# A change to a kernel

A Trainium2 kernel in Tile for eight cores. Each change is traced through the code before it is run; then its result is given, and at the end why.

## The inputs

From the reference program:

~~~python
D_MODEL = 1024
BATCH = 1
SEQ = 1024
DEPTH = 1
GRID_W = 64
CTX_LEN = 256
N_Q_HEADS = 8
N_KV_HEADS = 2
HEAD_DIM = 64
GROUP = N_Q_HEADS // N_KV_HEADS
ATTN_DIM = N_Q_HEADS * HEAD_DIM
KV_DIM = N_KV_HEADS * HEAD_DIM
CONV_DIM = D_MODEL - ATTN_DIM
MIX_DIM = ATTN_DIM + CONV_DIM
CONV_K = 3
OFF_K = ATTN_DIM
OFF_V = OFF_K + KV_DIM
OFF_B = OFF_V + KV_DIM
OFF_C = OFF_B + CONV_DIM
OFF_U = OFF_C + CONV_DIM
MIX_IN_DIM = OFF_U + CONV_DIM
D_FF = 2816
N_MOD = 9
ROPE_THETA = 10000.0
Q_BLOCK = 128
ATTN_SCALE = HEAD_DIM ** -0.5
EPS = 1e-6
kernel_name = "hybrid_dit_attn_shortconv_macaron"
_drawn_inputs = setup_float32
def setup_float32(seed: int = 0) -> dict:
    key = jax.random.key(0)
    ks = jax.random.split(key, 24)
    f32 = jnp.float32
    nrm = lambda k, shape, s: jax.random.normal(k, shape, f32) * s
    gain = lambda k, shape: 1.0 + 0.05 * jax.random.normal(k, shape, f32)
    return {
        "x": nrm(ks[0], (BATCH, SEQ, D_MODEL), 1.0),
        "c": nrm(ks[1], (BATCH, D_MODEL), 1.0),
        "ctx": nrm(ks[2], (BATCH, CTX_LEN, D_MODEL), 1.0),
        "c_ctx": nrm(ks[3], (D_MODEL,), 1.0),
        "w_ada": nrm(ks[4], (DEPTH, D_MODEL, N_MOD * D_MODEL), 0.5 * D_MODEL ** -0.5),
        "b_ada": nrm(ks[5], (DEPTH, N_MOD * D_MODEL), 0.02),
        "norm_ffn1": gain(ks[6], (DEPTH, D_MODEL)),
        "w_ffn1_in": nrm(ks[7], (DEPTH, D_MODEL, 2 * D_FF), D_MODEL ** -0.5),
        "w_ffn1_out": nrm(ks[8], (DEPTH, D_FF, D_MODEL), D_FF ** -0.5),
        "norm_mix": gain(ks[9], (DEPTH, D_MODEL)),
        "w_mix_in": nrm(ks[10], (DEPTH, D_MODEL, MIX_IN_DIM), D_MODEL ** -0.5),
        "q_norm": gain(ks[11], (DEPTH, HEAD_DIM)),
        "k_norm": gain(ks[12], (DEPTH, HEAD_DIM)),
        "conv_w": nrm(ks[13], (DEPTH, CONV_K, CONV_DIM), CONV_K ** -0.5),
        "attn_out_norm": gain(ks[14], (DEPTH, ATTN_DIM)),
        "conv_out_norm": gain(ks[15], (DEPTH, CONV_DIM)),
        "w_mix_out": nrm(ks[16], (DEPTH, MIX_DIM, D_MODEL), MIX_DIM ** -0.5),
        "norm_ffn2": gain(ks[17], (DEPTH, D_MODEL)),
        "w_ffn2_in": nrm(ks[18], (DEPTH, D_MODEL, 2 * D_FF), D_MODEL ** -0.5),
        "w_ffn2_out": nrm(ks[19], (DEPTH, D_FF, D_MODEL), D_FF ** -0.5),
        "final_norm": gain(ks[20], (D_MODEL,)),
    }
def setup_float32(seed=0):
    import zlib
    import numpy as np
    out = dict(_drawn_inputs(seed))
    spreads = {}
    factors = {'ctx': 3.343,
     'norm_ffn1': 7.09,
     'norm_mix': 3.115,
     'q_norm': 8.0,
     'k_norm': 8.0,
     'attn_out_norm': 26.546,
     'conv_out_norm': 24.854,
     'norm_ffn2': 7.902}
    for name, (base, spread) in spreads.items():
        noise = np.random.default_rng([zlib.crc32(name.encode()), seed]).standard_normal(out[name].shape)
        drawn = base * np.exp(spread * noise) if base else spread * noise
        out[name] = __import__('jax').numpy.asarray(drawn.astype(out[name].dtype))
    for name, factor in factors.items():
        out[name] = (out[name] * factor).astype(out[name].dtype)
    return out
def setup_inputs():
    return {k: jnp.asarray(v).astype(jnp.bfloat16) for k, v in setup_float32(0).items()}
~~~

## The kernel

This version passes the check below. Parts that the changes do not touch are left out, as marked.

~~~python
import numpy as np
import ml_dtypes
from concourse import mybir, bass
from concourse.libnrt import (
    PhysicalAddress,
    get_dma_mask_from_physical,
    logical_to_physical_core_id,
)
BF = mybir.dt.bfloat16
F16 = mybir.dt.float16
F32 = mybir.dt.float32
AF = mybir.ActivationFunctionType
ALU = mybir.AluOpType
AX = mybir.AxisListType.X
POOL = mybir.EngineType.Pool
EPS = 1e-6
IB = [(0, 2), (2, 5), (5, 8), (8, 11)]
SEND_AFTER = {3: (0, 4), 7: (4, 8), 9: (8, 10), 10: (10, 11)}
def input_shard_spec():
    return {"x": (None, ("core_a", "core_b"), None), "ctx": (None, ("core_a", "core_b"), None)}
def _tables():
    eye = np.eye(128, dtype=np.float32)
# ... lines 23 to 35 left out
    ang = np.concatenate(
        [(tok // 64).astype(np.float32)[:, None] * inv, (tok % 64).astype(np.float32)[:, None] * inv], 1
    )
    d = (np.arange(128) % 64) // 2
    cs = np.stack([np.cos(ang)[:, d].T, np.sin(ang)[:, d].T], 1).astype(np.float32)
    return tbf, np.ascontiguousarray(cs)
def kernel(tc, ins, outs):
    nc = tc.nc
    V, S, P, T = nc.vector, nc.scalar, nc.gpsimd, nc.tensor
    G = [list(range(8))]
# ... lines 46 to 55 left out
    ORDERED = {mybir.EngineType.PE, mybir.EngineType.Activation, mybir.EngineType.DVE}
# ... lines 57 to 74 left out
    ):
        def ps(dt=F32, tag="ps"):
            return pp.tile([128, 512 if dt == F32 else 1024], dt, name=tag, tag=tag, bufs=6 if tag == "ps" else 2)
        bulks = []
        def load(out, in_, depth=3):
            d = nc.sync.dma_start(out=out, in_=in_)
            if len(bulks) >= depth:
                tc.add_manual_dep(
                    d.ins, bulks[-depth].ins.name,
                    mybir.DependencyInfo(mybir.DependencyClass.Sync, mybir.DependencyReason.DATA),
                    reason="pace",
                )
            bulks.append(d)
            return d
        adaA = cp.tile([128, 8, 4], F32, name="adaA")
        adaB = cp.tile([128, 8, 14], F32, name="adaB")
        recv1 = cp.tile([128, 11, 160], F16, name="recv1")
        KV = cp.tile([128, 3, 8, 160], F16, name="KV")
        KAB, KA, KB, vall = KV[:, 0:2], KV[:, 0], KV[:, 1], KV[:, 2]
        edges = cp.tile([128, 10, 8], F16, name="edges")
# ... lines 95 to 97 left out
        warm = cp.tile([128, 512], F16, name="warm", tag="gu")
# ... lines 99 to 104 left out
        ct = cp.tile([16, 128], BF, name="ct")
        nc.sync.dma_start(out=ct[0:8], in_=ins["c"].rearrange("o (t p) -> (o t) p", p=128))
        nc.sync.dma_start(out=ct[8:16], in_=ins["c_ctx"].rearrange("(t p) -> t p", p=128))
        cbf = cp.tile([128, 480], BF, name="cbf")
        S.dma_start(out=cbf[:], in_=dbf[:, :])
        idb, blk = cbf[:, 0:128], cbf[:, 256:384]
        xeo = cp.tile([128, 2, 1024], BF, name="xeo", tag="wgc")
        xce = cp.tile([64, 1024], BF, name="xce", tag="xc")
        xd, cd = ins["x"][0], ins["ctx"][0]
        S.dma_start(out=xeo[:, 0], in_=xd[0:128, :])
        S.dma_start(out=xeo[:, 1], in_=xd[128:256, :])
        prm0 = cp.tile([24, 128], BF, name="prm0")
        S.dma_start(out=prm0[0:16], in_=ins["b_ada"][:, 0:2048].rearrange("o (t p) -> (o t) p", p=128))
        S.dma_start(out=prm0[16:24], in_=ins["norm_ffn1"].rearrange("o (t p) -> (o t) p", p=128))
        c16 = cp.tile([128, 256], F16, name="c16")
        V.tensor_copy(c16[:], cbf[:, 0:256])
        idf, perm = c16[:, 0:128], c16[:, 128:256]
        sel16 = cp.tile([64, 64], F16, name="sel16")
        V.tensor_copy(sel16[:], cbf[0:64, bass.ds(jv * 32 + 384, 64)])
        selb = cp.tile([64, 32], BF, name="selb")
        V.tensor_copy(selb[:], cbf[0:64, bass.ds(jv * 32 + 384, 32)])
        prm = cp.tile([94, 128], BF, name="prm")
        def pin(inst, other, sync):
            tc.add_manual_dep(
                inst.ins, other.ins.name,
                mybir.DependencyInfo(
                    mybir.DependencyClass.Sync if sync else mybir.DependencyClass.NoSync, mybir.DependencyReason.DATA
                ),
                reason="order",
            )
            return inst
        def load_prm(behind):
            def ld(**kw):
                pin(P.dma_start(**kw), behind, True)
# ... lines 139 to 151 left out
        wA = cp.tile([128, 8, 256], BF, name="wA", tag="wkv")
        load(wA[:], wada[:, :, bass.ds(pid * 256, 256)])
        nc.sync.dma_start(out=xce[:], in_=cd[:, :])
        def batch(todo, depth):
            def go(lo, hi, behind=None):
                for o, i in todo[lo:hi]:
                    d = load(o, i, depth)
                    if behind is not None:
                        pin(d, behind, True)
                        behind = None
            return go
        def load_win(w, depth):
            wv = w[0].rearrange("(k p) (h s n) -> p k h s n", p=128, h=2, s=2)
            tiles, todo = [], []
            for b, (a, e) in enumerate(IB):
                wt = cp.tile([128, 8, 2, (e - a) * 128], BF, name=f"win{b}", tag=f"win{b}")
# ... lines 168 to 175 left out
        def load_wout(w, depth):
            wv = w[0].rearrange("(s k p) n -> p s k n", p=128, s=2)
            tiles, todo = {}, []
            for ch in range(2):
                for half in range(2):
                    wt = cp.tile([128, 11, 512], BF, name=f"wo{half}{ch}", tag=f"wo{half}{ch}")
# ... lines 182 to 188 left out
        def load_wout_cols(w, depth):
            wv = w[0].rearrange("(s k p) n -> p s k n", p=128, s=2)
            tiles, todo = [], []
            for half in range(2):
                wt = cp.tile([128, 11, 512], BF, name=f"wc{half}", tag=f"wo{half}0")
                for a, e in ((0, 3), (3, 6), (6, 9), (9, 11)):
                    todo.append((wt[:, a:e, :], wv[:, bass.ds(jo if half else j, 1), a:e, bass.ds(j * 512, 512)]))
                tiles.append(wt)
            return tiles, batch(todo, depth)
        win1, go1 = load_win(ins["w_ffn1_in"], 3)
        go1(0, 2)
        csx = cp.tile([128, 2, 128], F32, name="csx", tag="csx")
        onesb = cp.tile([128, 128], BF, name="onesb")
        V.memset(onesb[:], 1.0)
        onesh = cp.tile([128, 128], F16, name="onesh")
        V.memset(onesh[:], 1.0)
        c1 = cp.tile([128, 1], F32, name="c1")
        V.memset(c1[:], 1.0)
        ceps = cp.tile([128, 1], F32, name="ceps")
        V.memset(ceps[:], EPS)
        def rsq(out, in_, scale):
            S.activation(out, in_, AF.Ln, bias=ceps[0:out.shape[0]], scale=scale)
            S.activation(out, out, AF.Exp, scale=-0.5)
        def warmup(n):
            pw = ps()
            for _ in range(n):
                T.matmul(pw[:], warm[:, 0:128], warm[:], start=True, stop=True)
# ... lines 216 to 219 left out
        ) as cc:
            sems = list(cc.sems)
            def bcast(dst, src, pat):
                sem = sems.pop(0)
                inc = cc.remote_dma_broadcast_einops(dst, src, remote_sem=sem, repeat=pat)
                cc.wait_inc(sem, inc, acquire=[dst])
            def pair_send(*moves):
                sem = sems.pop(0)
                for rank, rid, pnc, mask in arms(128, lambda r: r ^ 1):
                    for dst, src in moves:
                        if callable(src):
                            src = src(rank)
                        cc.remote_dma(dst, src, remote_sem=sem, pid=pnc, routing_id=rid, dma_engine_mask=mask)
                cc.wait_inc(sem, 16 * len(moves), acquire=[d for d, _ in moves])
            m = cp.tile([128, 72, 2], F32, name="m")
            def addb(lo, hi, src, b):
                V.tensor_tensor(
                    out=m[:, lo:hi, :], in0=src, in1=b.unsqueeze(2).to_broadcast([128, hi - lo, 2]), op=ALU.add,
                )
            def gains(chunk, norm, nm):
                g = cp.tile([128, 8, 2], F32, name=nm)
                V.scalar_tensor_tensor(
                    out=g[:], in0=m[:, chunk * 8:chunk * 8 + 8, :], scalar=1.0,
                    in1=norm.unsqueeze(2).to_broadcast([128, 8, 2]), op0=ALU.add, op1=ALU.mult,
                )
                return g
            xsel = cp.tile([128, 1024], BF, name="xsel", tag="xo")
            hbuf = cp.tile([128, 2816], F16, name="h", tag="h")
            h = hbuf[:, 0:2560].rearrange("p (t a c) -> p t a c", t=8, a=2)
            with tc.manual_schedule(engines=ORDERED):
# ... lines 250 to 252 left out
                se = cp.tile([128, 16], F32, name="se")
                S.activation(se[:], pc[:, 0:16], AF.Exp, scale=-1.0)
                V.tensor_scalar(se[:], se[:], 1e30, 1e30, op0=ALU.min, op1=ALU.min)
                ss = cp.tile([128, 2], F32, name="ss")
                ssc = cp.tile([64, 1], F32, name="ssc")
                j1 = wk.tile([128, 1024], F16, name="j1", tag="junk", bufs=1)
                j2 = wk.tile([128, 1024], F16, name="j2", tag="sg")
                S.activation(j1[:], xeo[:, 0], AF.Square, accum_out=ss[:, 0:1])
                V.scalar_tensor_tensor(out=j2[:], in0=xeo[:, 1], scalar=1.0, in1=xeo[:, 1], op0=ALU.mult, op1=ALU.mult, accum_out=ss[:, 1:2])
                S.activation(se[:], se[:], AF.Ln, bias=c1[:])
                S.activation(se[:], se[:], AF.Exp, scale=-1.0)
                sc = cp.tile([128, 16], F16, name="sc")
                V.tensor_tensor(out=sc[:], in0=se[:], in1=pc[:, 0:16], op=ALU.mult)
# ... lines 266 to 268 left out
                def normal(nm, jj):
                    xh = cp.tile([128, 1024], F16, name="xn" + nm, tag="xn" + nm)
                    V.tensor_scalar(xh[:].unsqueeze(1), xeo[:, bass.ds(jj, 1)], ss[:, bass.ds(jj, 1)], None, op0=ALU.mult)
                    xn.append(xh)
                normal("o", jv)
                S.activation(j1[0:64], xce[:], AF.Square, accum_out=ssc[:])
                rsq(ssc[:], ssc[:], 1.0 / 1024)
                warmup(8)
# ... lines 277 to 280 left out
                sA = cp.tile([128, 4], F32, name="sA")
# ... lines 282 to 286 left out
                pr0 = cp.tile([128, 24], F32, name="pr0")
# ... lines 288 to 302 left out
                xh = cp.tile([64, 1024], F16, name="xnc", tag="xnc")
                V.tensor_scalar(xh[:], xce[:], ssc[:], None, op0=ALU.mult)
                xn.append(xh)
                for t in range(8):
                    T.matmul(pcs[t // 4][:, t % 4 * 64:t % 4 * 64 + 64], xn[2][:, t * 128:t * 128 + 128], sel16[:], start=True, stop=True)
                warmup(2)
                EV = "x0 c0 x1 c1 c2 c3 x4 x5", "x2 x3 c4 c5 x6 c6 x7 c7"
                for step in range(8):
                    for eng in range(2):
# ... lines 312 to 319 left out
                        if eng == 0:
                            hv = V.tensor_scalar(dst, src, gs1[:, t, v:v + 1], m[:, t, v:v + 1], op0=ALU.mult, op1=ALU.add)
                        else:
                            S.activation(dst, src, AF.Identity, bias=m[:, t, v:v + 1], scale=gs1[:, t, v:v + 1])
            pin(V.tensor_copy(xsel[:].unsqueeze(1), xeo[:, bass.ds(jv, 1)]), hv, False)
            load_prm(hv)
            wB0 = cp.tile([128, 8, 512], BF, name="wB0", tag="wgb")
            wB1 = cp.tile([128, 8, 512], BF, name="wB1", tag="wu")
# ... lines 328 to 333 left out
            for nm, c0, n in (("wkv", 512, 256), ("wq", 0, 512), ("wgc", 1280, 512), ("wu", 1792, 512), ("wgb", 768, 512)):
                wt = cp.tile([128, 8, n], BF, name=nm + "t", tag=nm)
# ... lines 336 to 340 left out
            wmot = cp.tile([128, 8, 1024], BF, name="wmot", tag="wmo")
            wma, wmc = wmot[:, 0:4], wmot[:, 4:8]
            wcv = wmo[512:1024].rearrange("(t p) n -> p t n", p=128)
            def load_wmot():
                load(wmot[:, 4:6], wcv[:, 0:2])
                load(wmot[:, 6:8], wcv[:, 2:4])
                for hh in range(2):
                    load(wmot[hh * 64:hh * 64 + 64, 0:4], wmo[hh * 256:hh * 256 + 256].rearrange("(t d) n -> d t n", d=64))
            def gated(g, u, n, hid_out, nb=1):
                e = wk.tile([128, 320], F32, name="sg", tag="sg")
                S.activation(e[:, 0:n], g[:, 0:n], AF.Exp, scale=-1.0)
                V.tensor_scalar(e[:, 0:n], e[:, 0:n], 1e30, 1e30, op0=ALU.min, op1=ALU.min)
                S.activation(e[:, 0:n], e[:, 0:n], AF.Ln, bias=c1[:])
                S.activation(e[:, 0:n], e[:, 0:n], AF.Exp, scale=-1.0)
                V.tensor_tensor(out=e[:, 0:n], in0=e[:, 0:n], in1=g[:, 0:n], op=ALU.mult)
                pat = "p (a b c) -> p a b c" if nb > 1 else "p (a c) -> p a c"
                kw = {"a": 2, "b": nb} if nb > 1 else {"a": 2}
                return V.tensor_tensor(
                    out=hid_out, in0=e[:, 0:n].rearrange(pat, **kw), in1=u[:, 0:n].rearrange(pat, **kw), op=ALU.mult,
                )
            sB = cp.tile([128, 14], F32, name="sB")
            xT = cp.tile([128, 8, 160], BF, name="xT", tag="xT")
            def ada_rest():
                pb_ = ps(tag="acc")
                for i in range(7):
                    w_, c0 = (wB0, i * 128) if i < 4 else (wB1, (i - 4) * 128)
                    for k in range(8):
                        T.matmul(pb_[:, 2 * i:2 * i + 2], w_[:, k, c0:c0 + 128], scv[:, k, :], start=(k == 0), stop=(k == 7))
                V.tensor_copy(sB[:], pb_[:, 0:14])
                bcast(adaB[:], sB[:], "R p f -> S p R f")
            def x_transposed():
                pb, pbc = ps(BF, "acc"), ps(tag="acc")
                for t in range(8):
                    T.transpose(pb[:, t * 128:t * 128 + 128], xsel[:, t * 128:t * 128 + 128], idb)
                    T.matmul(pbc[:, t * 32:t * 32 + 32], xce[:, t * 128:t * 128 + 128], selb[:], start=True, stop=True)
                V.tensor_copy(xT[:, :, 0:128], pb[:].rearrange("p (t c) -> p t c", t=8))
                V.tensor_copy(xT[:, :, 128:160], pbc[:, 0:256].rearrange("p (t c) -> p t c", t=8))
            hid = cp.tile([128, 2, 11, 160], F16, name="hid", tag="hid")
# ... lines 379 to 396 left out
            pr = cp.tile([128, 94], F32, name="pr")
# ... lines 398 to 401 left out
            gate1 = cp.tile([128, 8, 2], F32, name="gate1")
            V.tensor_scalar(gate1[:], m[:, 16:24, :], 0.5, None, op0=ALU.mult)
            gq, gk = pr[:, 92:93], pr[:, 93:94]
            cosq = cp.tile([128, 128], F16, name="cosq")
            sinq = cp.tile([128, 128], F16, name="sinq")
            gq8 = cp.tile([128, 1], F32, name="gq8")
            V.tensor_scalar(gq8[:], gq, 0.125, None, op0=ALU.mult)
            V.tensor_scalar(cosq[:], csx[:, 0, :], gq8[:], None, op0=ALU.mult)
            pin(V.tensor_copy(sinq[:], csx[:, 1, :]), glast, False)
            cosk = cp.tile([128, 160], F16, name="cosk")
            sink = cp.tile([128, 160], F16, name="sink")
            V.memset(cosk[:], 1.0)
            V.memset(sink[:], 0.0)
            pin(V.tensor_copy(cosk[:, 0:128], csx[:, 0, :]), glast, False)
            V.tensor_scalar(cosk[:], cosk[:], gk, None, op0=ALU.mult)
            pin(V.tensor_copy(sink[:, 0:128], csx[:, 1, :]), glast, False)
            permq = cp.tile([128, 128], F16, name="permq")
            permk = cp.tile([128, 128], F16, name="permk")
            V.tensor_scalar(permq[:], perm, gq8[:], None, op0=ALU.mult)
            V.tensor_scalar(permk[:], perm, gk, None, op0=ALU.mult)
            qAB = cp.tile([128, 2, 512], F16, name="qAB", tag="xp")
            qA, qB = qAB[:, 0], qAB[:, 1]
            pin(P.memset(qB[0:64], 0.0), hv, True)
            pin(P.memset(qA[64:128], 0.0), hv, True)
            nbx = cp.tile([128, 4, 65], BF, name="nbx")
            pin(P.memset(nbx[:], 0.0), hv, True)
            x1 = cp.tile([128, 8, 160], F32, name="x1", tag="x1")
            mid = cp.tile([128, 2832], F16, name="mid", tag="h")
# ... lines 430 to 432 left out
            for i in range(12):
                P.tensor_scalar(dcv[:, i], idf, pr[:, 80 + i:81 + i], None, op0=ALU.mult)
            ss1 = ps(tag="acc")
            for ch in range(2):
# ... lines 437 to 445 left out
                for q in range(4):
                    t = ch * 4 + q
                    for v, c0, c1_ in ((0, 0, 128), (1, 128, 160)):
                        V.scalar_tensor_tensor(
                            out=x1[:, t, c0:c1_], in0=ys[q][:, c0:c1_], scalar=gate1[:, t, v:v + 1], in1=xT[:, t, c0:c1_],
                            op0=ALU.mult, op1=ALU.add,
                        )
                    sq = wk.tile([128, 160], BF, name="sq1", tag="sq1")
                    S.activation(sq[:], x1[:, t, :], AF.Square)
                    T.matmul(ss1[:, 0:160], onesb[:], sq[:], start=(t == 0), stop=(t == 7))
                    E = V if t > 4 else P
                    for v, c0, c1_ in ((0, 0, 128), (1, 128, 160)):
                        E.tensor_scalar(x1g[:, t, c0 + 2 * v:c1_ + 2 * v], x1[:, t, c0:c1_], gm[:, t, v:v + 1], None, op0=ALU.mult)
            wkv, wq, wgc, wu, wgb = (wmx[n] for n in ("wkv", "wq", "wgc", "wu", "wgb"))
            with tc.manual_schedule(engines=ORDERED | {POOL}):
                vaug = cp.tile([128, 10, 2, 128], F16, name="vaug", tag="hid")
                P.memset(vaug[:], 1.0)
                r1h = cp.tile([128, 160], F16, name="r1h")
                r1f = wk.tile([128, 160], F32, name="r1f", tag="tm")
                S.activation(r1f[:], ss1[:, 0:160], AF.Ln, bias=ceps[:], scale=1.0 / 1024)
                S.activation(r1h[:], r1f[:], AF.Exp, scale=-0.5)
                hm = cp.tile([128, 8, 128], F16, name="hm", tag="xT")
                zb = c16[:, 0:128].unsqueeze(1).to_broadcast([128, 4, 128])
                zl = qB[32:64, 0:128]
                def zero(bank):
                    T.matmul(bank[:], zl, zb[32:64], start=True, stop=False, skip_group_check=True)
                def busy(n):
                    pw = ps()
                    for _ in range(n):
                        T.matmul(pw[:], idf, zb, start=True, stop=True)
# ... lines 476 to 480 left out
                def q_proj(t):
                    for k in range(8):
                        T.matmul(
                            qps[t // 2][:, t % 2 * 129:t % 2 * 129 + 129], wq[:, k, t * 128:t * 128 + 128], x1g[:, k, 0:129],
                            start=(k == 0), stop=(k == 7),
                        )
                bias = cp.tile([128, 8], F32, name="bias")
                def kv_out(dst, src, b):
                    V.tensor_copy(bias[:, b:b + 2], src[:, 128:130])
                    for v, o, i in ((0, slice(0, 128), slice(0, 128)), (1, slice(128, 160), slice(130, 162))):
                        V.tensor_tensor(out=dst[:, o], in0=src[:, i], in1=r1h[:, o], op=ALU.mult)
                        V.tensor_scalar(dst[:, o], dst[:, o], bias[:, b + v:b + v + 1], None, op0=ALU.add)
                def proj(w, p_, t0, t1):
                    for t in range(t0, t1):
                        for k in range(8):
                            T.matmul(p_[:, t * 128:t * 128 + 128], w[:, k, t * 128:t * 128 + 128], hm[:, k, :], start=(k == 0), stop=(k == 7))
                def hm_out(t):
                    V.tensor_tensor(
                        out=hm[:, t:t + 2, :], in0=x1g[:, t:t + 2, 0:128],
                        in1=r1h[:, 0:128].unsqueeze(1).to_broadcast([128, 2, 128]), op=ALU.mult,
                    )
                    S.activation(hm[:, t + 1], hm[:, t + 1], AF.Identity, bias=m[:, 25 + t, 0:1])
                    V.tensor_scalar(hm[:, t], hm[:, t], m[:, 24 + t, 0:1], None, op0=ALU.add)
                qxb = wk.tile([128, 512], F16, name="qxb", tag="pT", bufs=3)
                qsq = wk.tile([128, 512], BF, name="qsq", tag="pT", bufs=3)
                qrr = wk.tile([128, 512], F16, name="qrr", tag="pT", bufs=3)
                qt1 = wk.tile([128, 512], F16, name="qt1", tag="junk", bufs=1)
# ... lines 508 to 510 left out
                def q_out(b):
                    cq = slice(b * 256, b * 256 + 256)
                    qv = f2(qps[b][:, 0:258])
                    V.tensor_copy(bias[:, 4 + 2 * b:6 + 2 * b], qv[:, :, 128])
                    V.tensor_tensor(out=f2(qxb[:, cq]), in0=qv[:, :, 0:128], in1=bc2(r1h), op=ALU.mult)
                    for t in (2 * b + 1, 2 * b):
                        q_ = qxb[:, t * 128:t * 128 + 128]
                        if t % 2 == 0:
                            V.tensor_scalar(q_, q_, bias[:, 4 + t:5 + t], None, op0=ALU.add)
                        else:
                            S.activation(q_, q_, AF.Identity, bias=bias[:, 4 + t:5 + t])
                    P.tensor_tensor(out=f2(qt1[:, cq]), in0=f2(qxb[:, cq]), in1=bc2(cosq), op=ALU.mult)
                    return S.activation(qsq[:, cq], qxb[:, cq], AF.Square)
                def q_mm(b):
                    cq = slice(b * 256, b * 256 + 256)
                    T.matmul(qpm[:, cq], permq[:], qxb[:, cq], start=True, stop=True)
                    T.matmul(qss[:, cq], blk, qsq[:, cq], start=True, stop=True)
                def q_norm(b):
                    cq = slice(b * 256, b * 256 + 256)
                    rsq(qrr[:, cq], qss[:, cq], 1.0)
                def q_rope():
                    cqs = [slice(b * 256, b * 256 + 256) for b in range(2)]
                    for cq in cqs:
                        V.tensor_tensor(out=f2(qt2[:, cq]), in0=f2(qpm[:, cq]), in1=bc2(sinq), op=ALU.mult)
                    for cq in cqs:
                        V.tensor_tensor(out=qt1[:, cq], in0=qt1[:, cq], in1=qt2[:, cq], op=ALU.add)
                    for s_ in range(2):
                        for b, cq in enumerate(cqs):
                            dv = (qA, qB)[b][b * 64:b * 64 + 64].rearrange("p (j s c) -> p j s c", s=2, c=128)
                            src = slice(s_ * 64, s_ * 64 + 64)
                            V.tensor_tensor(out=dv[:, :, s_, :], in0=f2(qt1[src, cq]), in1=f2(qrr[src, cq]), op=ALU.mult)
                ks = cp.tile([128, 160], F16, name="ks")
                vs = cp.tile([128, 160], F16, name="vs")
                kxb = wk.tile([128, 160], F16, name="kxb", bufs=1)
                ksq = wk.tile([128, 160], BF, name="ksq", tag="sq1")
                krr = wk.tile([128, 160], F32, name="krr", tag="tm")
                kt1 = wk.tile([128, 160], F32, name="kt1", tag="sg")
                kt2 = wk.tile([128, 160], F32, name="kt2", tag="sg")
                kv_out(kxb, kps, 0)
                S.activation(ksq[:], kxb[:], AF.Square)
                P.tensor_tensor(out=kt1[:], in0=kxb[:], in1=cosk[:], op=ALU.mult)
                for t in range(3):
# ... lines 553 to 560 left out
                V.tensor_tensor(out=kt2[:], in0=kpm[:, 0:160], in1=sink[:], op=ALU.mult)
                V.tensor_tensor(out=kt1[:], in0=kt1[:], in1=kt2[:], op=ALU.add)
                hm_out(2)
                V.tensor_tensor(out=ks[:], in0=kt1[:], in1=krr[:], op=ALU.mult)
                bcast(KA[0:64], ks[0:64], "R p f -> S p R f")
                bcast(KB[64:128], ks[64:128], "R p f -> S p R f")
                qt2 = wk.tile([128, 512], F16, name="qt2", tag="sg")
                gcp = ps()
                zero(gcp)
                def gc(k0, k1):
                    for k in range(k0, k1):
                        for t in range(4):
                            T.matmul(
                                gcp[:, t * 128:t * 128 + 128], wgc[:, k, t * 128:t * 128 + 128], hm[:, k, :],
                                start=False, stop=(k == 7), skip_group_check=True,
                            )
# ... lines 577 to 600 left out
                gcs = wk.tile([128, 512], F16, name="gcs", tag="pT", bufs=3)
                S.copy(gcs[:], gcp[:])
                gbs = cp.tile([128, 512], F16, name="gbs", tag="csx")
# ... lines 604 to 608 left out
                mx = cp.tile([128, 4, 2, 3], F32, name="mx")
                aT = cp.tile([128, 4, 128], F32, name="aT", tag="xnc")
                ag = cp.tile([128, 4, 128], F16, name="ag", tag="xc")
                asq = cp.tile([128, 4, 128], BF, name="asq", tag="xo")
                CH = ((0, 512), (512, 1024), (1024, 1280))
                P1 = [(kv, c) for c in range(3) for kv in range(2)]
                def score(n):
                    t, i = divmod(n, 6)
                    kv, c = P1[i]
                    a, e = CH[c]
                    sp = ps()
                    T.matmul(sp[:, 0:e - a], qf[kv][:, t * 128:t * 128 + 128], Kf[kv][:, a:e], start=True, stop=True)
                    V.reduce_max(mx[:, t, kv, c:c + 1], sp[:, 0:e - a], axis=AX)
                    if i == 5:
                        maxrow(t)
                def maxrow(t):
                    V.tensor_reduce(nbx[:, t, 0:1], mx[:, t, 1, :], axis=AX, op=ALU.max, negate=True)
                    V.tensor_reduce(nbx[:, t, 64:65], mx[:, t, 0, :], axis=AX, op=ALU.max, negate=True)
                def rows(t):
                    rp = ps()
                    T.matmul(rp[0:65, 0:128], nbx[:, t, :], idb, start=True, stop=True)
                    cq = slice(t * 128, t * 128 + 128)
                    copy = V.tensor_copy if t == 3 else S.copy
                    copy(qA[64:65, cq], rp[64:65, 0:128])
                    copy(qB[0:1, cq], rp[0:1, 0:128])
                def vtrans(b):
                    pv = ps(F16, "acc")
                    for i in range(5):
                        kt = b * 5 + i
                        T.transpose(pv[:, i * 128:i * 128 + 128], vflat[:, kt * 128:kt * 128 + 128], idf)
                    S.copy(vaug[:, b * 5:b * 5 + 5, :, 0:64], pv[:, 0:640].rearrange("p (i g c) -> p i g c", i=5, g=2))
# ... lines 640 to 644 left out
                us = wk.tile([128, 512], F16, name="us", tag="pT", bufs=3)
                S.copy(us[:], up[:])
                gu = cp.tile([128, 4, 130], F16, name="gu", tag="gu")
# ... lines 648 to 651 left out
                es = cp.tile([128, 4, 2], F16, name="es")
# ... lines 653 to 665 left out
                def conv_edges():
                    V.tensor_copy(gu[:, :, 0:1], ev[:, bass.ds(pidv, 1), :, 1:2].rearrange("p r t c -> p (r t) c"))
                    V.tensor_copy(gu[:, :, 129:130], ev[:, bass.ds(pidv + 2, 1), :, 0:1].rearrange("p r t c -> p (r t) c"))
                scx = cp.tile([128, 4, 128], F32, name="scx", tag="xnp")
                scn = cp.tile([128, 4, 128], F16, name="scn")
                def conv():
                    cv = ps()
                    for t in range(4):
                        for w in range(3):
                            T.matmul(cv[:, t * 128:t * 128 + 128], dcv[:, 4 * w + t], gu[:, t, w:w + 128], start=(w == 0), stop=(w == 2))
                    V.tensor_tensor(out=scx[:].rearrange("p t c -> p (t c)"), in0=cv[:], in1=gbs[:], op=ALU.mult)
                def conv_square():
                    sq = wk.tile([128, 512], BF, name="csq", tag="sg")
                    xx = scx[:].rearrange("p t c -> p (t c)")
                    P.tensor_tensor(out=sq[:], in0=xx, in1=xx, op=ALU.mult)
                    for t in range(4):
                        P.tensor_scalar(scn[:, t], scx[:, t], pr[:, 76 + t:77 + t], None, op0=ALU.mult)
                    return sq
                def conv_norm(sq):
                    sp = ps()
                    for t in range(4):
                        T.matmul(sp[:, 0:128], onesb[:], sq[:, t * 128:t * 128 + 128], start=(t == 0), stop=(t == 3))
                    rf = wk.tile([128, 128], F32, name="crf", tag="tm")
                    S.activation(rf[:], sp[:, 0:128], AF.Ln, bias=ceps[:], scale=1.0 / 512)
                    rr = wk.tile([128, 128], F16, name="crr", tag="ra")
                    S.activation(rr[:], rf[:], AF.Exp, scale=-0.5)
                    return rr
                def conv_scale(rr):
                    V.tensor_tensor(out=scn[:], in0=scn[:], in1=rr[:].unsqueeze(1).to_broadcast([128, 4, 128]), op=ALU.mult)
                accs = {}
                lis = {}
                def finish_l(t):
                    if t == 3:
                        return
                    acc = accs[t, 0]
                    li = wk.tile([64, 256], F32, name="li", tag="li", bufs=1)
                    if t == 2:
                        V.reciprocal(li[:], acc[64:128, 0:256])
                    else:
                        S.activation(li[:], acc[64:128, 0:256], AF.Ln)
                        S.activation(li[:], li[:], AF.Exp, scale=-1.0)
                    lis[t] = li
                def finish_k(kv):
                    if kv == 0:
                        lis[3] = wk.tile([64, 256], F32, name="li", tag="li", bufs=1)
                    li = lis[3][:, kv * 128:kv * 128 + 128]
                    S.activation(li, accs[3, kv][64:128, kv * 128:kv * 128 + 128], AF.Ln)
                    S.activation(li, li, AF.Exp, scale=-1.0)
                    finish_t(3, kv)
                def finish_t(t, kv):
                    c = slice(kv * 128, kv * 128 + 128)
                    V.tensor_tensor(out=aT[kv * 64:kv * 64 + 64, t], in0=accs[t, kv][0:64, c], in1=lis[t][:, c], op=ALU.mult)
                def finish_a(t):
                    if t == 3:
                        S.activation(asq[:, t], aT[:, t], AF.Square)
                        V.tensor_scalar(ag[:, t], aT[:, t], pr[:, 72 + t:73 + t], None, op0=ALU.mult)
                    else:
                        finish_t(t, 0)
                        finish_t(t, 1)
                        P.tensor_tensor(out=asq[:, t], in0=aT[:, t], in1=aT[:, t], op=ALU.mult)
                        P.tensor_scalar(ag[:, t], aT[:, t], pr[:, 72 + t:73 + t], None, op0=ALU.mult)
                ptx = wk.tile([128, 2, 512], F16, name="ptx", tag="junk", bufs=1)
                pts = {}
                def st_(n):
                    t, g = divmod(n, 5)
                    st = ps()
                    for b in range(4):
                        kv, kt = divmod(g * 4 + b, 10)
                        T.matmul(
                            st[:, b * 128:b * 128 + 128], Kf[kv][:, kt * 128:kt * 128 + 128],
                            qf[kv][:, t * 128:t * 128 + 128], start=True, stop=True,
                        )
                    pt_ = ptx[:, n % 2] if n % 4 > 1 else wk.tile([128, 512], F16, name="pT", tag="pT", bufs=3)[:]
                    S.activation(pt_, st[:], AF.Exp)
                    pts[n] = pt_
                def pv_(n):
# ... lines 742 to 755 left out
                zc = cp.tile([128, 8, 128], F32, name="zc", tag="wq")
                ycs = {}
                def mix_conv(b):
                    if b % 2 == 0:
                        ycs[b // 2] = ps()
                    y = ycs[b // 2]
                    for t in (2 * b, 2 * b + 1):
                        c = slice(t % 4 * 128, t % 4 * 128 + 128)
                        for k in range(4):
                            T.matmul(y[:, c], wmc[:, k, t * 128:t * 128 + 128], scn[:, k], start=(k == 0), stop=(k == 3))
                def mix_z(b):
                    for t in range(4 * b, 4 * b + 4):
                        c = slice(t % 4 * 128, t % 4 * 128 + 128)
                        V.scalar_tensor_tensor(
                            out=zc[:, t], in0=ycs[b][:, c], scalar=m[:, 40 + t, 0:1], in1=x1[:, t, 0:128], op0=ALU.mult, op1=ALU.add,
                        )
                nsc = 9
                for n in range(20):
                    t, g = divmod(n, 5)
                    if g == 4 and t < 3:
                        rows(t + 1)
                    st_(n)
                    while nsc < min(24, 9 + (n + 1) * 1.2):
                        score(nsc)
                        nsc += 1
                    if n == 6:
                        conv_edges()
                    if n == 8:
                        conv()
                    if n == 9:
                        csq = conv_square()
                    if n == 12:
                        crr = conv_norm(csq)
                    if n == 14:
                        conv_scale(crr)
                    if n > 1:
                        pv_(n - 2)
                    if g == 2 and t:
                        finish_a(t - 1)
                    if n == 18:
                        mix_conv(0)
                finish_k(0)
                pv_(18)
                pv_(19)
                finish_k(1)
                mix_conv(1)
                mix_conv(2)
                finish_a(3)
                mix_z(0)
                ssa = ps(tag="acc")
                for t in range(4):
                    T.matmul(ssa[:, 0:128], onesb[:], asq[:, t], start=(t == 0), stop=(t == 3))
                mix_conv(3)
                raf = wk.tile([128, 128], F32, name="raf", tag="tm")
                ra = wk.tile([128, 128], F16, name="ra")
                S.activation(raf[:], ssa[:, 0:128], AF.Ln, bias=ceps[:], scale=1.0 / 512)
                S.activation(ra[:], raf[:], AF.Exp, scale=-0.5)
                an = cp.tile([128, 4, 128], F16, name="an", tag="gu")
                for t in range(0, 4, 2):
                    V.tensor_tensor(
                        out=an[:, t:t + 2], in0=ag[:, t:t + 2], in1=ra[:].unsqueeze(1).to_broadcast([128, 2, 128]), op=ALU.mult
                    )
                mix_z(1)
                yb = [ps() for _ in range(4)]
                for t in range(8):
                    for k in range(4):
                        T.matmul(
                            yb[t // 2][:, (t % 2) * 128:(t % 2) * 128 + 128], wma[:, k, t * 128:t * 128 + 128], an[:, k],
                            start=(k == 0), stop=(k == 3),
                        )
                x2 = cp.tile([128, 8, 128], F32, name="x2", tag="wkv")
                x2g = cp.tile([128, 8, 129], F16, name="x2g", tag="xp")
                P.tensor_copy(x2g[:, :, 128:129], m[:, 48:56, 0:1])
                sq2 = wk.tile([128, 8, 128], BF, name="sq2", tag="sg")
                ss2 = ps(tag="acc")
                for t in range(8):
                    V.scalar_tensor_tensor(
                        out=x2[:, t], in0=yb[t // 2][:, (t % 2) * 128:(t % 2) * 128 + 128], scalar=m[:, 40 + t, 0:1],
                        in1=zc[:, t], op0=ALU.mult, op1=ALU.add,
                    )
                    S.activation(sq2[:, t], x2[:, t], AF.Square)
                    if t in (0, 2, 4):
                        P.tensor_scalar(x2g[:, t, 0:128], x2[:, t], g2[:, t, 0:1], None, op0=ALU.mult)
                for t in (1, 3, 5, 6, 7):
                    V.tensor_scalar(x2g[:, t, 0:128], x2[:, t], g2[:, t, 0:1], None, op0=ALU.mult)
                gus = {}
                def own_raw(*ii):
                    for i in ii:
                        gus[i] = ps(), ps()
                    for n, k in enumerate(KO):
                        for i in ii:
                            b = 0 if i < 2 else 1
                            cols = slice((i - IB[b][0]) * 128, (i - IB[b][0]) * 128 + 128)
                            for h_ in range(2):
                                T.matmul(gus[i][h_][:, 128:257], win2[b][:, k, h_, cols], x2g[:, k], start=(n == 0), stop=(n == 7))
                        if ii[0] == 0 and n in (0, 3):
                            for t in range(5) if n == 0 else range(5, 8):
                                T.matmul(ss2[:, 0:128], onesb[:], sq2[:, t], start=(t == 0), stop=(t == 7))
                KO = (0, 2, 4, 1, 3, 5, 6, 7)
                own_raw(0, 1)
                own_raw(2)
                r2f = wk.tile([128, 128], F32, name="r2f", tag="tm")
                r2h = wk.tile([128, 128], F16, name="r2h", tag="ra")
                S.activation(r2f[:], ss2[:, 0:128], AF.Ln, bias=ceps[:], scale=1.0 / 1024)
                S.activation(r2h[:], r2f[:], AF.Exp, scale=-0.5)
                h2 = cp.tile([128, 8, 128], F16, name="h2", tag="xno")
                for q in (0, 2, 4, 6, 8, 10):
                    if q < 8:
                        V.tensor_tensor(
                            out=h2[:, q:q + 2], in0=x2g[:, q:q + 2, 0:128], in1=r2h[:].unsqueeze(1).to_broadcast([128, 2, 128]), op=ALU.mult
                        )
                        hl = S.activation(h2[:, q + 1], h2[:, q + 1], AF.Identity, bias=m[:, 49 + q, 0:1])
                    if q > 2:
                        V.tensor_scalar(h2[:, q - 4], h2[:, q - 4], m[:, 44 + q, 0:1], None, op0=ALU.add)
                pair_send((h2r, h2[:]))
                x2h = cp.tile([128, 8, 128], F16, name="x2h", tag="xc")
                P.tensor_copy(x2h[:], x2[:])
                pair_send((x2r, lambda rank: x2h[:, 4 - rank % 2 * 4:8 - rank % 2 * 4]))
                b2 = cp.tile([128, 8], F32, name="b2")
                for i in range(3):
                    for h_ in range(2):
                        pq, bq = gus[i][h_], b2[:, 2 * i + h_:2 * i + h_ + 1]
                        V.tensor_copy(bq, pq[:, 256:257])
                        V.tensor_tensor(out=pq[:, 128:256], in0=pq[:, 128:256], in1=r2h[:], op=ALU.mult)
                        if h_ == 0:
                            V.tensor_scalar(pq[:, 128:256], pq[:, 128:256], bq, None, op0=ALU.add)
                        else:
                            S.activation(pq[:, 128:256], pq[:, 128:256], AF.Identity, bias=bq)
            gow2(5, 8, hl)
            hid2 = cp.tile([128, 11, 2, 2, 64], F16, name="hid2", tag="wu")
            hid2s = cp.tile([128, 11, 2, 2, 64], F16, name="hid2s", tag="wgb")
            fin = [cp.tile([128, 8, 258], F32, name=f"fin{b}", tag=f"wo{b}1") for b in range(2)]
            def f2in(b, i, half):
                if half == 0:
                    tag = "acc" if i == 3 else "ps"
                    gus[i] = ps(tag=tag), ps(tag=tag)
                cols = slice((i - IB[b][0]) * 128, (i - IB[b][0]) * 128 + 128)
                src = (h2, h2r)[half]
                for h_ in range(2):
                    for k in range(8):
                        T.matmul(
                            gus[i][h_][:, 128 - half * 128:256 - half * 128], win2[b][:, k, h_, cols], src[:, k],
                            start=(k == 0), stop=(k == 7),
                        )
            def token_major():
                x2s = cp.tile([128, 4, 2, 2, 64], F16, name="x2s", tag="xnp")
                P.tensor_copy(x2s[:, :, :, 1, :], x2r.rearrange("p t (b c) -> p t b c", b=2))
                V.tensor_copy(x2s[:, :, :, 0, :], x2h[:, bass.ds(jv * 4, 4), :].rearrange("p t (b c) -> p t b c", b=2))
                xt2 = cp.tile([128, 2, 512], F16, name="xt2", tag="xo")
                pb = ps(F16, "acc")
                for b in range(2):
                    for t in range(4):
                        T.transpose(pb[:, (b * 4 + t) * 128:(b * 4 + t) * 128 + 128], x2s[:, t, b].rearrange("p a c -> p (a c)"), idf)
                S.copy(xt2[:].rearrange("p b c -> p (b c)"), pb[:])
                m8 = cp.tile([128, 512], F32, name="m8", tag="wq")
                mj = cp.tile([128, 4], F32, name="mj")
                V.tensor_copy(mj[:], m[:, bass.ds(jv * 4 + 64, 4), 0:1].rearrange("p t o -> p (t o)"))
                pm = ps(tag="acc")
                for t in range(4):
                    dg = wk.tile([128, 128], F16, name="dg")
                    V.tensor_scalar(dg[:], idf, mj[:, t:t + 1], 0.5, op0=ALU.mult, op1=ALU.mult)
                    T.matmul(pm[:, t * 128:t * 128 + 128], onesh[:], dg[:], start=True, stop=True)
                S.copy(m8[:], pm[:])
                return xt2, m8
            def gate_weights(half):
                w_ = wout2[half][:, :, 320:512]
                P.tensor_tensor(out=w_, in0=w_, in1=m8[:, 320:512].unsqueeze(1).to_broadcast([128, 11, 192]), op=ALU.mult)
            f2in(1, 3, 0)
            for b, (a, e) in enumerate(IB):
                for i in range(a, e):
                    if i > 3:
                        f2in(b, i, 0)
                    f2in(b, i, 1)
                    done = gated(*gus[i], 256, hid2s[:, i].rearrange("p b a c -> p a b c"), 2)
                    for a in range(2):
                        V.tensor_copy(hid2[:, i, :, a], hid2s[:, i, :, 1 - a])
                    if i in SEND_AFTER:
                        s, t = SEND_AFTER[i]
                        pair_send((recv2[:, s:t], hid2s[:, s:t].rearrange("p k b a c -> p k (b a c)")))
                    if i == 5:
                        xt2, m8 = token_major()
                        gate_weights(0)
                    if i == 7:
                        gate_weights(1)
                    if i in (3, 4):
                        pin(P.memset(fin[i - 3][:], 0.0), done, True)
        fnB = cp.tile([128, 512], BF, name="fnB", tag="csx")
        nc.sync.dma_start(out=fnB[:], in_=ins["final_norm"][bass.ds(j * 512, 512)].partition_broadcast(128))
        x3 = cp.tile([128, 512], F32, name="x3", tag="wkv")
        xf32 = cp.tile([128, 2, 258], F32, name="xf", tag="xno")
        xf = xf32[:].bitcast(F16)
        r3 = cp.tile([128, 2, 4], F32, name="r3")
        od = outs[0][0].rearrange("(q e b c) n -> q b e c n", e=2, b=2, c=64)
        ob = [cp.tile([128, 4, 1024], BF, name=f"ob{b}", tag=f"win{b}") for b in range(2)]
        with tc.collective(replica_groups=G, shared_outs=[t[:] for t in fin], sems=4) as cc:
            sems = list(cc.sems)
            def gather(b, lo, hi):
                sem = sems.pop(0)
                dst, src = fin[b][:, :, lo:hi], xf32[:, b, lo:hi]
                for rank, rid, pnc, mask in arms(512, lambda r: 0):
                    if rank == 0:
                        cc.wait_entry_barrier(synchronizes=[t[:] for t in fin])
                        cc.wait_inc(sem, RECV0, acquire=[dst])
                        continue
                    for d, s_ in (((0, 64), (64, 128)), ((64, 128), (0, 64))) if rank % 2 else (((0, 128), (0, 128)),):
                        cc.remote_dma(
                            dst[d[0]:d[1], rank], src[s_[0]:s_[1]], remote_sem=sem, pid=pnc, routing_id=rid, dma_engine_mask=mask
                        )
            def half_out(o, b, half, c0, c1_):
                for k in range(11):
                    lhs = recv2[:, k, b * 128:b * 128 + 128] if half else hid2[:, k, b].rearrange("p a c -> p (a c)")
                    T.matmul(
                        o[:, 0:c1_ - c0], lhs, wout2[half][:, k, c0:c1_],
                        start=(half == 0 and k == 0), stop=(half == 1 and k == 10),
                    )
                if half == 0 and c1_ == 512:
                    a = max(c0, 320)
                    T.matmul(o[:, a - c0:c1_ - c0], idf, xt2[:, b, a:c1_], start=False, stop=False)
            def finish_cols(o, b, c0, c1_):
                for i, (a, e) in enumerate(((0, 320), (320, 512))):
                    if not c0 <= a < c1_:
                        continue
                    xx = o[:, a - c0:e - c0]
                    if i == 0:
                        V.tensor_tensor(out=x3[:, a:e], in0=xx, in1=m8[:, a:e], op=ALU.mult)
                        V.tensor_tensor(out=x3[:, a:e], in0=x3[:, a:e], in1=xt2[:, b, a:e], op=ALU.add)
                        xx = x3[:, a:e]
                    junk = wk.tile([128, 512], F16, name="junk", tag="junk", bufs=1)
                    S.activation(junk[:, 0:e - a], xx, AF.Square, accum_out=xf32[:, b, 256 + i:257 + i])
                    V.tensor_tensor(out=xf[:, b, a:e], in0=xx, in1=fnB[:, a:e], op=ALU.mult)
            def row_scale(b):
                V.tensor_copy(fin[b][:, 0, 256:258], xf32[:, b, 256:258])
                tot = wk.tile([128, 4], F32, name="tot")
                V.tensor_reduce(
                    tot[:], fin[b][:, :, 256:258].rearrange("p (q e) f -> p q e f", e=2), axis=mybir.AxisListType.XY, op=ALU.add
                )
                S.activation(tot[:], tot[:], AF.Ln, bias=ceps[:], scale=1.0 / 1024)
                S.activation(r3[:, b], tot[:], AF.Exp, scale=-0.5)
            def store(b, q, on_act):
                f16 = fin[b][:].bitcast(F16)
                for e in range(2):
                    src = xf[:, b, 0:512] if q == e == 0 else f16[:, 2 * q + e, 0:512]
                    dst = ob[b][:, q, e * 512:e * 512 + 512]
                    if on_act:
                        S.mul(dst, src, r3[:, b, q:q + 1])
                    else:
                        V.tensor_scalar(dst, src, r3[:, b, q:q + 1], None, op0=ALU.mult)
                nc.sync.dma_start(out=od[q, b], in_=ob[b][:, q])
            oA, oD, oB, oC = ps(), ps(), ps(), ps()
            half_out(oA, 0, 0, 0, 320)
            half_out(oD, 0, 0, 320, 512)
            half_out(oA, 0, 1, 0, 320)
            finish_cols(oA, 0, 0, 320)
            gather(0, 0, 160)
            half_out(oD, 0, 1, 320, 512)
            finish_cols(oD, 0, 320, 512)
            gather(0, 160, 258)
            half_out(oB, 1, 0, 0, 320)
            half_out(oB, 1, 1, 0, 320)
            finish_cols(oB, 1, 0, 320)
            gather(1, 0, 160)
            half_out(oC, 1, 0, 320, 512)
            half_out(oC, 1, 1, 320, 512)
            row_scale(0)
            store(0, 0, False)
            store(0, 1, False)
            finish_cols(oC, 1, 320, 512)
            gather(1, 160, 258)
            store(0, 2, False)
            store(0, 3, False)
            row_scale(1)
            for q in range(4):
                store(1, q, q == 2)
RECV0 = 5 * 16 + 6 * 8
~~~

## The check

Each version is built for the chip and then run in the instruction-level simulator with its race detector on. The run must end, and the outputs must be finite and agree with the reference within bounds. A version can fail by a data race, a semaphore race, a deadlock, NaN or inf, wrong values, a read of memory that it has not written, or a refusal by the build. The simulator fills memory that was never written with NaN and refuses most reads of bytes that still belong to an earlier tile. Tile gives a tile its slot at its first write; tiles of one tag take their slots in the order in which the code first writes them, while other ready work may be reordered; a deadlock over slots is found when the kernel is built. The race detector takes semaphore waits and drains, with what follows from them, as order. Queue order serves between TensorE's matmuls and transposes, except in the row-tile case below; on another engine it does not order a compute instruction's write after an earlier compute instruction's read, whatever the distance. It also counts as data races, when nothing orders them, two engines on one PSUM bank and 32-partition quadrant, reads included; two matmuls from different row tiles of one tiling mode into one bank and quadrant; and two Pool instructions in which different Q7 cores both read or both write the same 16 partitions, the cores being counted from each operand's start partition. A wait on an engine's compute instruction covers its earlier compute instructions. Most reads of SBUF or PSUM bytes last written under another tensor's name are refused, padding included.

## Change 1, to the kernel above

~~~diff
--- before.py
+++ after.py
@@ -981,16 +981,14 @@
                         V.tensor_tensor(out=x3[:, a:e], in0=x3[:, a:e], in1=xt2[:, b, a:e], op=ALU.add)
                         xx = x3[:, a:e]
                     junk = wk.tile([128, 512], F16, name="junk", tag="junk", bufs=1)
-                    S.activation(junk[:, 0:e - a], xx, AF.Square, accum_out=xf32[:, b, 256 + i:257 + i])
+                    S.activation(junk[:, 0:e - a], xx, AF.Square, scale=1.0 / 32, accum_out=xf32[:, b, 256 + i:257 + i])
                     V.tensor_tensor(out=xf[:, b, a:e], in0=xx, in1=fnB[:, a:e], op=ALU.mult)
             def row_scale(b):
-                V.tensor_copy(fin[b][:, 0, 256:258], xf32[:, b, 256:258])
-                tot = wk.tile([128, 4], F32, name="tot")
-                V.tensor_reduce(
-                    tot[:], fin[b][:, :, 256:258].rearrange("p (q e) f -> p q e f", e=2), axis=mybir.AxisListType.XY, op=ALU.add
-                )
-                S.activation(tot[:], tot[:], AF.Ln, bias=ceps[:], scale=1.0 / 1024)
-                S.activation(r3[:, b], tot[:], AF.Exp, scale=-0.5)
+                P.tensor_copy(fin[b][:, 0, 256:258], xf32[:, b, 256:258])
+                tot = wk.tile([128, 8], F32, name="tot")
+                P.tensor_tensor(out=tot[:], in0=fin[b][:, :, 256], in1=fin[b][:, :, 257], op=ALU.add)
+                P.tensor_tensor(out=r3[:, b], in0=tot[:, 0:8:2], in1=tot[:, 1:8:2], op=ALU.add)
+                P.tensor_scalar(r3[:, b], r3[:, b], EPS, -0.5, op0=ALU.add, op1=ALU.pow)
             def store(b, q, on_act):
                 f16 = fin[b][:].bitcast(F16)
                 for e in range(2):
@@ -1010,19 +1008,19 @@
             half_out(oD, 0, 1, 320, 512)
             finish_cols(oD, 0, 320, 512)
             gather(0, 160, 258)
+            row_scale(0)
             half_out(oB, 1, 0, 0, 320)
             half_out(oB, 1, 1, 0, 320)
             finish_cols(oB, 1, 0, 320)
             gather(1, 0, 160)
             half_out(oC, 1, 0, 320, 512)
             half_out(oC, 1, 1, 320, 512)
-            row_scale(0)
             store(0, 0, False)
             store(0, 1, False)
             finish_cols(oC, 1, 320, 512)
-            gather(1, 160, 258)
             store(0, 2, False)
             store(0, 3, False)
+            gather(1, 160, 258)
             row_scale(1)
             for q in range(4):
                 store(1, q, q == 2)
~~~

### Trace

1. The hunks in order.
 - `finish_cols`: the Square activation gets `scale=1.0 / 32`; it touches `xf32[:, b, 256+i]` and tile `junk`.
 - `row_scale`: a Vector copy, a Vector XY reduce and two ScalarE activations become four Pool instructions; they touch `fin[b][:, :, 256:258]`, `xf32`, `tot` (now [128, 8], pool `wk`), `r3[:, b]`.
 - Tail order: `row_scale(0)` moves up to directly after `gather(0, 160, 258)`; `gather(1, 160, 258)` moves behind `store(0, 2)` and `store(0, 3)`.

2. Is the scale arithmetic equal? Before: sum over 1024 columns of x², then Ln(sum/1024 + EPS), then Exp(-0.5·). Now Square(x/32) = x²/1024, accumulated, so the sum over all eight ranks' columns is the mean; `+ EPS` then `pow -0.5` gives (mean + EPS)^-0.5. A ScalarE ACTIVATE computes func(scale·in + bias), so the scale acts before the square: (1/32)² = 1/1024. `junk` is F16 and only shrinks. The accumulator output is fp32 into `xf32`. Both slots i = 0 and i = 1 get the same scale, so the parts are consistent. Equal.

3. Index check of the new reduction. `fin[b]` is [128, 8, 258] F32. `fin[b][:, :, 256]` is [128, 8] with a step of 258 elements, and `[:, :, 257]` likewise. `tot[:, r] = part0[r] + part1[r]` for r = 0..7. The old form viewed the rank axis as (q e), e = 2, reduced over e and f, giving q = r // 2. New: `tot[:, 0:8:2]` takes ranks 0, 2, 4, 6 and `tot[:, 1:8:2]` ranks 1, 3, 5, 7; q = 0 gets r 0 + 1, q = 3 gets 6 + 7. `r3[:, b]` is [128, 4]. Shapes 4, 4, 4 agree. Same sums.

4. Is each operand legal on Pool? All of `fin`, `xf32`, `tot`, `r3` are SBUF tiles (`cp` or `wk`; `wk` already holds P operands such as `sq`, tag "sg"). GpSimd cannot touch PSUM, and nothing here is PSUM. `tensor_copy`, `tensor_tensor` and `tensor_scalar` all appear on P above in passing code. The op `ALU.pow` with `ALU.add` is new: the passing code uses no pow. Does the enum or the Pool builder refuse it? No printed line shows pow, and the Trainium skill does not say what GpSimd accepts among tensor_scalar operations. A refusal cannot be derived from the lines. The base is mean + 1e-6 > 0, so pow has no NaN case, provided every `fin` slot holds data.

5. Who writes `fin[b][:, :, 256:258]` before the read? Rank slot 0 is written by `P.tensor_copy(fin[b][:, 0, 256:258], xf32[:, b, 256:258])`. Slots 1..7 arrive by `gather(b, 160, 258)`, whose `dst = fin[b][:, :, 160:258]` is acquired in `cc.wait_inc(sem, RECV0, acquire=[dst])`. RECV0 = 5·16 + 6·8 = 128 is unchanged, since the moves per gather are unchanged: three even ranks with one transfer, four odd ranks with two. With `row_scale(0)` now directly after `gather(0, 160, 258)`, the acquire precedes it in trace order, as before. For b = 1, `gather(1, 160, 258)` still precedes `row_scale(1)`. No read moves ahead of its acquire.

6. Does the P copy conflict with the incoming remote writes? It writes rank slot 0 of `fin`, while the remote writes go to slots 1..7. Nevertheless `acquire=[dst]` covers slot 0 of columns 160:258, so the copy is ordered after the wait, as the Vector copy was. The memset of `fin` by Pool lies before the collective. The outgoing gather reads `xf32[:, b, 160:258]`; the copy also only reads that. Two reads do not conflict.

7. Pool to Pool dependencies: copy → add reads `fin` slot 0; add → add reads `tot`; add → scalar reads `r3`. The GpSimd page warns that consecutive Pool instructions are not a barrier between cores. Each operand here spans partitions 0..127 from start partition 0, so core k reads only what core k wrote, and Tile derives RAW dependencies on these tiles and emits semaphores. The in-place `P.tensor_scalar(r3, r3)` reads and writes the same elements. For "different Q7 cores on the same 16 partitions": all operands start at 0, so none.

8. Readers of `r3`: `V.tensor_scalar(dst, src, r3[:, b, q:q+1], ...)` and, at q == 2 of b = 1, `S.mul(dst, src, r3[:, 1, 2:3])`. These are cross-engine reads after the Pool write, which Tile tracks. `r3[:, 0]` and `r3[:, 1]` occupy disjoint bytes: offsets 0..15 and 16..31. `row_scale(1)` may write `r3[:, 1]` while stores read `r3[:, 0]`: disjoint.

9. Slots of `tot`: the tag is the name, [128, 8] F32, 32 bytes instead of 16 before padding. Growth of at most tens of bytes per slot, and SBUF tiles are padded, so no space question arises. Two uses (b = 0, 1); a second use waits for release by the Pool adds.

10. Can the new order deadlock? The tail is after the `manual_schedule` blocks as printed, so engines may be reordered by the scheduler. On the receiving core, `cc.wait_inc` for `gather(0, 160, 258)` sits before `row_scale(0)`. Does a Pool instruction waiting for remote data block the core's own sends? If the sends of `gather(1, ...)` are issued from the Pool queue, they may follow `row_scale(0)` on Pool. Row scale 0 on core A waits for the arrival of gather(0, 160, 258) from every peer. Every peer's sends for that gather precede its own `row_scale(0)`, so each core sends gathers (0, ·) first, then waits, then sends (1, 0, 160). No core needs b = 1 data to send b = 0 data. No cycle.

11. Moving `gather(1, 160, 258)` behind `store(0, 2)`, `store(0, 3)`: these stores need `fin[0]`, `r3[:, 0]` and `ob[0]` only, all of b = 0. The wait for b = 0 is met by peers' earlier sends. `sems.pop(0)` is called four times in the same order, (0,·), (0,·), (1,·), (1,·), against `sems=4`; identical on every core since the program is one. The `arms` function is left out, but its calls are unchanged.

12. Does the arrival in `fin[1]` of columns 160:258 clash with anything moved? The stores for b = 0 read `fin[0]` and write `ob[0]`, whose tag is `win0`. `xf[:, 0, 0:512]` is F16 over `xf32` columns 0..255 of b = 0; `finish_cols(oC, 1, ...)` writes `xf[:, 1, 320:512]` and `xf32[:, 1, 257]`. No overlap.

13. PSUM: oA..oC are four "ps" tiles of six, unchanged; no reader moved off them. ScalarE loses the Ln/Exp; `ceps` and `AF.Ln` simply go unused here. Precision: mean and pow run in fp32, so no loss against Ln/Exp.

14. Weighing. No race, slot, semaphore or numeric fault follows from the lines. The riskiest new access is the Pool read of `fin[b][:, :, 256]` of remotely written slots, closed by `cc.wait_inc(sem, RECV0, acquire=[dst])` ahead of it. The remaining doubt is whether Pool accepts `ALU.pow`, which no line settles. The forecast is that it passes.

Verdict before the run: it passes the check (chance of passing: 80 in 100).

### Result

The version was refused by the build.

~~~text
AssertionError: tensor_scalar on nc.gpsimd: op0=add and op1=pow must each be one of bypass, add, subtract, mult, max, min, is_equal, is_gt, is_ge, is_le, is_lt, the Pool engine's TENSOR_SCALAR op set (neuron-cc: NCC_IXCG966 "Instruction engine check failed (Pool)"; a bit-vector op pair is a Vector-engine-only form there, NCC_IBIR766). not_equal and the bit-vector ops run on nc.vector.tensor_scalar; divide, pow, mod and abs_max on neither engine's tensor_scalar
~~~

## Trying a fix

The message refuses a `tensor_scalar` on `nc.gpsimd` with `op0=add` and `op1=pow`: `pow` is outside the Pool engine's `TENSOR_SCALAR` op set. The only such call is the new last line of `row_scale`, `P.tensor_scalar(r3[:, b], r3[:, b], EPS, -0.5, op0=ALU.add, op1=ALU.pow)`, which the change puts in place of the Ln and Exp activations. Step 4 named the doubt but left it open. The message also bars `pow` from Vector's `tensor_scalar`, so another engine for the same line is no cure. A repair has to supply (mean + EPS)^-0.5. ScalarE did this before: Ln with `bias=ceps[:]`, then Exp with `scale=-0.5`. The factor 1/1024 must not return, because `scale=1.0 / 32` in the Square already makes the sum a mean. The Pool sums and the new order can stay.

~~~diff
--- before.py
+++ after.py
@@ -989,5 +989,6 @@
                 P.tensor_tensor(out=tot[:], in0=fin[b][:, :, 256], in1=fin[b][:, :, 257], op=ALU.add)
                 P.tensor_tensor(out=r3[:, b], in0=tot[:, 0:8:2], in1=tot[:, 1:8:2], op=ALU.add)
-                P.tensor_scalar(r3[:, b], r3[:, b], EPS, -0.5, op0=ALU.add, op1=ALU.pow)
+                S.activation(r3[:, b], r3[:, b], AF.Ln, bias=ceps[:])
+                S.activation(r3[:, b], r3[:, b], AF.Exp, scale=-0.5)
             def store(b, q, on_act):
                 f16 = fin[b][:].bitcast(F16)
~~~

Both activations are forms that the passing kernel uses, and exp(-0.5 · ln(mean + EPS)) is the wanted value. Tile orders Ln after the Pool add into `r3[:, b]`. ScalarE may now wait for the b = 0 gather before the b = 1 squares, but every peer sends its b = 0 data without b = 1 work, so no cycle arises. No tile or count is added. The remaining risk is a fault in the moved gather that the refusal hid. Chance of passing: 86 in 100.

The patched version passed the check.

The run confirms that the patched version builds and passes the check; it was not run on a chip. The patch cures the fault: no `pow` is left, and Ln and Exp supply the same root. It gives up one part of the change, since the root is back on ScalarE, where it may wait for remote data. The Pool sums, the `1.0 / 32` scale and both moves in the tail stay; no run tested them singly.

## Why change 1 failed

The deciding rule is that an op of the `ALU` enum is valid only where the exact instruction form on that engine takes it. Here the rule comes from the build's message. Before the change the printed Pool `tensor_scalar` calls used only `op0=ALU.mult` with no second op, and the root in `row_scale` never went through `tensor_scalar`.

On a chip. The build refuses this version, so no program exists and nothing reaches a chip.

The trace in hindsight. Step 4 found the place but was given too little weight. It noted that "The op `ALU.pow` with `ALU.add` is new: the passing code uses no pow", then closed with "A refusal cannot be derived from the lines", and step 14 let that doubt weigh little. The printed code gave a warning, since the old `row_scale` took its root through Ln and Exp on ScalarE. That does not prove the refusal; the builder's op set does. A first use of an op on Pool deserved to be the leading risk.

Step 6 is also loose: `cc.wait_inc` executes nothing by default, and later accesses to the `acquire=` buffer wait; "ordered after the wait" holds in that sense only. Step 10 is false where it lets every core send and then wait for every peer: `arms(512, lambda r: 0)` aims every send at rank 0, whose arm calls `cc.wait_entry_barrier`, declares the count and then meets `continue`. So ranks 1 to 7 send and rank 0 alone takes their data; the conclusion that there is no cycle stands. Step 5 makes the same slip: on the other ranks slots 1 to 7 of `fin` keep the zeros of the Pool memset. Step 9 is wrong that the second `tot` waits for a release: `kt1` and `kt2` are live together under one tag of `wk` with its default count, so that pool gives each such tag at least two slots, and two uses of `tot` fit.

Step 2 is wrong that the mean is the sum over all eight ranks' columns: each mean adds two ranks, 512 columns from each, as step 3 indexes it. The sum 5·16 + 6·8 = 128 is right, and its eleven terms match three transfers from even ranks and eight from odd ranks; which of them count 16 and which 8 cannot be checked, since `arms` is not printed.

To carry over. When a change uses an ALU op in an instruction form or on an engine where the passing code does not use it, check that op against the allowed set of that exact instruction form: `tensor_scalar` refuses pow on Pool and Vector, while Ln and Exp on ScalarE supply the root.
